# A change to a kernel

A Trainium2 kernel in raw Bass. Each change is traced through the code before it is run; then its result is given, and at the end why.

## The inputs

From the reference program:

~~~python
D_MODEL = 1024
BATCH = 1
SEQ = 256
DEPTH = 2
GRID_W = 64
CTX_LEN = 256
EPS = 1e-6
N_BRANCH = 4
BRANCH_W = 512
POOL_GROUPS = 4
POOL_GC = BRANCH_W // POOL_GROUPS
POOL_WINDOWS = (2, 4, 8, 16)
DIFF_HEADS = 4
DIFF_DH = 64
DIFF_DV = BRANCH_W // DIFF_HEADS
DIFF_QBLOCK = 128
ROPE_BASE = 10000.0
SGU_GROUPS = 4
SGU_GC = BRANCH_W // SGU_GROUPS
SGU_CHUNK = 128
NA_HEADS = 8
NA_DH = BRANCH_W // NA_HEADS
NA_WIN_R = 8
NA_WIN_C = 16
N_EXPERTS = 16
EC_CAPACITY = 2
D_EXPERT = 1024
COL_SIZES = (
    DIFF_HEADS * 2 * DIFF_DH,
    BRANCH_W,
    BRANCH_W,
    BRANCH_W,
    DIFF_HEADS * 2 * DIFF_DH,
    BRANCH_W,
    BRANCH_W,
    BRANCH_W,
    BRANCH_W,
    N_BRANCH * D_MODEL,
)
KV_COLS = sum(COL_SIZES[:4])
IN_COLS = sum(COL_SIZES)
kernel_name = "hybrid_gated_branch_dit_block"
_drawn_inputs = setup_inputs
def setup_inputs(seed: int = 0) -> dict:
    key = jax.random.key(seed)
    ks = jax.random.split(key, 24)
    nrm = lambda k, shape, s: jax.random.normal(k, shape, jnp.float32) * s
    D, L, E, F = D_MODEL, DEPTH, N_EXPERTS, D_EXPERT
    return {
        'x': nrm(ks[0], (BATCH, SEQ, D), 1.0),
        'c': nrm(ks[1], (BATCH, D), 1.0),
        'ctx': nrm(ks[2], (BATCH, CTX_LEN, D), 1.0),
        'c_ctx': nrm(ks[3], (D,), 1.0),
        'w_mod': nrm(ks[4], (L, D, 6 * D), 0.5 * D ** -0.5),
        'b_mod': nrm(ks[5], (L, 6 * D), 0.02),
        'norm1_g': 1.0 + nrm(ks[6], (L, D), 0.02),
        'norm2_g': 1.0 + nrm(ks[7], (L, D), 0.02),
        'w_in': nrm(ks[8], (L, D, IN_COLS), D ** -0.5),
        'pool_w': nrm(ks[9], (L, POOL_GROUPS, POOL_GC, POOL_GC), POOL_GC ** -0.5),
        'pool_scale': 1.0 + nrm(ks[10], (L, BRANCH_W), 0.1),
        'diff_lambda': nrm(ks[11], (L, 4, DIFF_DH), 0.1),
        'diff_subln_g': 1.0 + nrm(ks[12], (L, DIFF_DV), 0.02),
        'sgu_norm_g': 1.0 + nrm(ks[13], (L, BRANCH_W), 0.02),
        'sgu_w': nrm(ks[14], (L, SGU_GROUPS, SGU_CHUNK, SGU_CHUNK), SGU_CHUNK ** -0.5),
        'sgu_b': 1.0 + nrm(ks[15], (L, SGU_GROUPS, SGU_CHUNK), 0.1),
        'na_rpb': nrm(ks[16], (L, NA_HEADS, 2 * NA_WIN_R - 1, 2 * NA_WIN_C - 1), 0.1),
        'w_br': nrm(ks[17], (L, N_BRANCH, BRANCH_W, D), BRANCH_W ** -0.5),
        'w_out': nrm(ks[18], (L, D, D), D ** -0.5),
        'router_w': nrm(ks[19], (L, D, E), D ** -0.5),
        'moe_w1': nrm(ks[20], (L, E, D, F), D ** -0.5),
        'moe_w3': nrm(ks[21], (L, E, D, F), D ** -0.5),
        'moe_w2': nrm(ks[22], (L, E, F, D), F ** -0.5),
        'final_g': 1.0 + nrm(ks[23], (D,), 0.02),
    }
def setup_inputs(seed=0):
    import zlib
    import numpy as np
    out = dict(_drawn_inputs(seed))
    spreads = {}
    factors = {'norm1_g': 5.33,
     'norm2_g': 5.848,
     'diff_lambda': 3.451,
     'diff_subln_g': 8.0,
     'sgu_norm_g': 8.0,
     'sgu_b': 3.22,
     'na_rpb': 8.0,
     'final_g': 2.908}
    for name, (base, spread) in spreads.items():
        noise = np.random.default_rng([zlib.crc32(name.encode()), seed]).standard_normal(out[name].shape)
        drawn = base * np.exp(spread * noise) if base else spread * noise
        out[name] = __import__('jax').numpy.asarray(drawn.astype(out[name].dtype))
    for name, factor in factors.items():
        out[name] = (out[name] * factor).astype(out[name].dtype)
    return out
~~~

## The kernel

This version passes the check below. Parts that the changes do not touch are left out, as marked.

~~~python
import math
from contextlib import ExitStack
import numpy as np
import concourse.bass as bass
from concourse import mybir
D = 1024
T = 256
L = 2
GRID_W = 64
NBR = 4
E = 16
CAP = 2 * T // E
# ... lines 13 to 16 left out
KD = D // 128
MQ = 256
PQ = D // MQ
NEG = -1.0e30
NSLOT = 6
ESLOT = 6
EARLY_SLOTS = 3
EXTRA = (2, 3)
GROUPS = [("su", "f", 3584), ("sv", "t", 4096), ("pz", "f", 3072), ("dk", "f", 0), ("dv", "t", 512),
# ... lines 26 to 30 left out
NW = 4 * len(GROUPS)
NC_ALL = NW + NBR * KD + KD
MERGE_ORDER = (0, 2, 1, 3)
# ... lines 34 to 77 left out
        self.sem, self.per_layer = sem, per_layer
    def at(self, layer, count):
        return self.sem, sum(self.per_layer[:layer]) + count
# ... lines 81 to 127 left out
def tr_units(l):
    blocks = attention_blocks(l)
    nb = len(blocks)
    units = []
    for i in range(attention_slots(l)):
        if i >= 7 and (i - 7) % 4 == 0 and (i - 7) // 4 < nb // 8:
            units.append(dict(kind="o", g=(i - 7) // 4, by="act", slot=i))
        if 0 <= i - 1 < nb:
            units.append(dict(kind="p", b=i - 1, a=0, by="act", slot=i))
            if blocks[i - 1][0] == "na":
                units.append(dict(kind="p", b=i - 1, a=1, by="dve", slot=i))
    for t, u in enumerate(units):
        u["t"] = t
# ... lines 141 to 150 stand in the diff
    steps = []
    for n in range(2 * half):
        u = dict(n=n, p=n // KD, v=n % KD, att=[], mod=[])
# ... lines 154 to 160 stand in the diff
        steps.append(u)
    return steps
def unit_events(u):
    mods = [("mod", m) for m in u["mod"]]
    events = [("gates", 0)] + mods[:-1] + [("gates", 1)] + mods[-1:] + [("proj", None)]
    n, k, order = len(u["att"]), len(events), []
    for i, e in enumerate(events):
        order.append(e)
        order += [("att", u["att"][j]) for j in range(n) if (j + 1) * k // n - 1 == i]
    return order
def paired(v, k):
    return v.rearrange("t (j p r) -> t j r p", p=128, r=4)[:, k // 4, k % 4, :]
def build(nc, A, out):
# ... lines 174 to 179 left out
    with ctx:
        def sb(name, shape, dt=f32, where=ctx):
            return where.enter_context(nc.sbuf_tensor(name, shape, dt))
        def signal(name, *per_layer):
            return Signal(ctx.enter_context(nc.semaphore(name)), list(per_layer))
        def counter(name):
            return ctx.enter_context(nc.semaphore(name))
        ring_par = sb("ring_par", [128, 8192])
        ring = ring_par[:, 0:NSLOT * 1024].rearrange("p (a b) -> p a b", a=NSLOT)
# ... lines 189 to 193 left out
            arena_r = sb("arena_r", [128, 8, 2048], f32r, rounded)
            nab_r = sb("nab_r", [128, 8 * 6 * GRID_W], f32r, rounded)
# ... lines 196 to 221 left out
        PS = ctx.enter_context(nc.psum_tensor("PS", [128, 8, 512], f32))
# ... lines 223 to 227 left out
            return arena[:, i:i + n, :].rearrange("p a b -> p (a b)")
        region = {nm: unit_of(i).rearrange("p (a b) -> p a b", a=4)
                  for nm, i in (("pz", 0), ("dq", 1), ("su", 2), ("nq", 3), ("sv", 3), ("dk", 4), ("nk", 5),
# ... lines 231 to 240 stand in the diff
        htmp = unit_of(6).rearrange("p (a b) -> p a b", a=4)
        g2r = unit_of(7)[:, 0:D]
        xn = work[:, 0:8, :].rearrange("p (m a) b -> p m (a b)", m=4)
# ... lines 244 to 247 left out
        espace = [unit_of(0, 2), unit_of(2, 2), unit_of(4, 2), e_wr[:, :, :].rearrange("p a b -> p (a b)"),
                  e_h[:, 0:2, :].rearrange("p a b -> p (a b)"), e_h[:, 2:4, :].rearrange("p a b -> p (a b)")]
        xspace = [ring_par[:, 0:4096], ring_par[:, 4096:8192], x_work[:, 2 * D:2 * D + 4096]]
# ... lines 251 to 268 left out
        half = small[:, 12:16]
# ... lines 270 to 280 left out
        at = work[:, 4:6, :]
        on = work[:, 6, :]
# ... lines 283 to 286 left out
        loaded = [counter(f"slot_loaded{i}") for i in range(NSLOT)]
        late_loaded = [counter(f"late_loaded{i}") for i in range(KD - NSLOT)]
        e_loaded = [counter(f"expert_loaded{i}") for i in range(ESLOT)]
        e_freed = [counter(f"expert_freed{i}") for i in range(ESLOT)]
        extra_loaded = [counter(f"extra_loaded{i}") for i in range(max(EXTRA))]
        last_loaded = [counter(f"last_loaded{i}") for i in range(2)]
        extra_used = counter("extra_used")
        consts_loaded = counter("consts_loaded")
        x_loaded = counter("x_loaded")
        par_loaded = [counter(f"par_loaded{l}") for l in range(L)]
        bias_loaded = counter("bias_loaded")
        gate_bias_loaded = [counter(f"gate_bias_loaded{l}") for l in range(L)]
        bias_masked = signal("bias_masked", 1, 1)
        half_ready = counter("half_ready")
        cond_ready = counter("cond_ready")
        MOD0 = 2
        MODS = [len(mod_steps(l)[0]) + len(mod_steps(l)[1]) + len(late_mod(l)) for l in range(L)]
        MS = [MOD0 + MODS[0], MODS[1]]
        mod_step = signal("mod_step", *[KD * n for n in MS])
# ... lines 306 to 332 left out
        WU = [w_units(l) for l in range(L)]
# ... lines 334 to 336 left out
        w_dve = signal("w_dve", *[n["dve"] for _, n in WU])
# ... lines 338 to 346 left out
        BL = [attention_blocks(l) for l in range(L)]
        NB = [len(b) for b in BL]
        TU = [tr_units(l) for l in range(L)]
        scores = signal("scores", *NB)
# ... lines 351 to 354 left out
        at_act = signal("at_act", *[n["act"] for _, n in TU])
        at_dve = signal("at_dve", *[n["dve"] for _, n in TU])
        pv = signal("pv", *NB)
        NG = [n // 4 for n in NB]
        o_square = signal("o_square", *[n // 2 for n in NG])
        o_ss = signal("o_ss", *[n // 2 for n in NG])
        o_rstd = signal("o_rstd", *[n // 2 for n in NG])
        o_norm = signal("o_norm", *NG)
        NM = NBR * KD
        projs = signal("projs", NM, NM)
        sigs = signal("sigs", NM, NM)
# ... lines 366 to 375 stand in the diff
        mix_sum = signal("mix_sum", *[2 * n for n in NT])
        mix_gated = signal("mix_gated", *[2 * n for n in NT])
# ... lines 378 to 398 left out
        GE = [128 // (CAP * streams(l)) for l in range(L)]
# ... lines 400 to 427 left out
        def e_place(l, n, first):
            if first and ESLOT <= n < ESLOT + EXTRA[l]:
                return n - ESLOT, None, None
            if not first or n >= ESLOT:
                n -= EXTRA[l]
            return None, n % ESLOT, n // ESLOT
        def uses(l, s):
            return len(range(s, 6 * E - EXTRA[l], ESLOT))
        def in_halves(l, s):
            return sum(e_place(l, 5 * GE[l] + g, False)[1] == s for g in range(GE[l]))
        def loaded_before(l, s):
            return sum(uses(m, s) - in_halves(m, s) for m in range(l))
        def freed_before(l, s):
            return sum(uses(m, s) + 1 for m in range(l))
        MERGE = [merge_steps(l) for l in range(L)]
        items, item_at = [], {}
        def item(kind, l, idx, release):
# ... lines 445 to 453 stand in the diff
            for k in range(KD):
                mod_item(0, n, k)
        for l in range(L):
            for q in range(NW + 2):
                item("chunk", l, q, w_lo.at(l, q + 1))
            done = MOD0 if l == 0 else 0
            for u in MERGE[l]:
                for m_, k in u["mod"][:-1]:
                    mod_item(l, done + m_, k)
                item("chunk", l, NW + u["n"] + 2, w_lo.at(l, NW + u["n"] + 3))
# ... lines 464 to 470 stand in the diff
                for k in range(NSLOT):
                    mod_item(l, done + MODS[l] - 1, k)
        def mod_of(l, n):
# ... lines 474 to 477 left out
            first, second = mod_steps(l)
            return (first + second + late_mod(l))[n]
# ... lines 480 to 485 left out
            order = tr_banks(l)
            return [(s, kp, order.index((s, kp))) for kp in range(4) for s in range(2)]
# ... lines 488 to 494 stand in the diff
            return 2 * NT[l] - 4
        def comb_bank(l, j, h):
# ... lines 497 to 506 left out
        def _(sync):
# ... lines 508 to 513 left out
            def load_items(lo, hi):
                for n in range(lo, hi):
                    kind, l, idx, _ = items[n]
                    if n >= NSLOT:
                        sync.wait_ge(*items[n - NSLOT][3])
                    dst = ring[:, n % NSLOT, :]
                    if kind == "mod":
                        ml, part = mod_of(l, idx // KD)
                        src = w_mod_v[ml, :, idx % KD, part * D:(part + 1) * D]
                    elif kind == "br":
                        p, v = idx // KD, idx % KD
                        src = w_br_v[l, MERGE_ORDER[p], :, :, v * 128:(v + 1) * 128]
                        dst = dst[:, 0:512].rearrange("p (k n) -> p k n", k=4)
                    elif idx < NW:
                        _, form, c = GROUPS[idx // 4]
                        ch = idx % 4
                        if form == "f":
                            src = w_in_v[l, :, :, c + ch * 128:c + (ch + 1) * 128]
                            dst = dst.rearrange("p (k n) -> p k n", k=KD)
                        else:
                            src = w_in_v[l, :, 2 * ch:2 * ch + 2, c:c + 512]
                            dst = dst.rearrange("p (k n) -> p k n", k=2)
                    elif idx < NW + NM:
                        n_ = idx - NW
                        c = GATE_COL + MERGE_ORDER[n_ // KD] * D + (n_ % KD) * 128
                        src = w_in_v[l, :, :, c:c + 128]
                        dst = dst.rearrange("p (k n) -> p k n", k=KD)
                    else:
                        src = w_out_v[l, idx - NW - NM]
                    sync.dma_start(dst, src).then_inc(loaded[n % NSLOT], 16)
                    if n in gates_out:
                        store_gates(*gates_out[n])
                    if n in gates_back:
                        spread_gates(*gates_back[n])
            def load_late(l):
                sync.wait_ge(*projs.at(l, NM))
                ml, part = mod_of(l, MS[l] - 1)
                for k in range(NSLOT, KD):
                    sync.dma_start(late_w[:, k - NSLOT, :],
                                   w_mod_v[ml, :, k, part * D:(part + 1) * D]).then_inc(late_loaded[k - NSLOT], 16)
            def store_gates(l, n):
                ml, part = mod_of(l, n)
                sync.wait_ge(*mod_part.at(l, n + 1))
                for s in range(streams(ml)):
                    sync.dma_start(gate_store[ml, part // 3, s, :, :], modp[s::32, n % 2, :]).then_inc(gate_stored.sem, 16)
            def spread_gates(l, n):
                ml, part = mod_of(l, n)
# ... lines 561 to 566 stand in the diff
                    if part == 2:
                        sync.dma_start(g1b[:, s, :], row(s, 128)).then_inc(gate_loaded.sem, 16)
                    else:
                        n_ = 128 // NS
                        sync.dma_start(g2r[s * n_:(s + 1) * n_, :], row(s, n_)).then_inc(gate_loaded.sem, 16)
            gates_out, gates_back = {}, {}
            for n, (kind, l, idx, _) in enumerate(items):
                if kind == "mod" and idx % KD == KD - 1 and mod_of(l, idx // KD)[1] % 3 == 2:
                    end = max(m for m, it in enumerate(items) if it[1] == l)
# ... lines 576 to 586 left out
            for l in range(L):
                end = max(n for n, it in enumerate(items) if it[1] == l) + 1
                late = end - NSLOT * len(late_mod(l))
                load_items(at_item, late)
                at_item = end
                G = GE[l]
# ... lines 593 to 595 left out
                def load_slot(i, n, first):
                    _, s, turn = e_place(l, n, first)
                    sync.wait_ge(e_freed[s], i * G + (freed_before(l, s) + 1 + turn))
                    sync.dma_start(espace[s], rows_of(i, n)).then_inc(e_loaded[s], 16)
                def load_extra(n):
                    e = n - ESLOT
                    if e == 0:
                        for m in range(end - NSLOT, end):
                            sync.wait_ge(*items[m][3])
                    elif e == 1:
                        sync.wait_ge(*shift_logits.at(l, 1))
                    else:
                        sync.wait_ge(*pv.at(l, NB[l]))
                        sync.wait_ge(*m_lo.at(l, KD))
                    sync.dma_start(xspace[e], rows_of(0, n)).then_inc(extra_loaded[e], 16)
                def load_last():
                    for g0 in range(0, G, 2):
                        for hh in range(2):
                            for g in (g0, g0 + 1):
                                n = 5 * G + g
                                _, s, turn = e_place(l, n, False)
                                if hh == 0:
                                    sync.wait_ge(e_freed[s], (NP[l] - 1) * G + (freed_before(l, s) + 1 + turn))
                                cols_ = slice(hh * 2048, (hh + 1) * 2048)
                                sync.dma_start(espace[s][:, cols_], rows_of(NP[l] - 1, n)[:, cols_])\
# ... lines 621 to 640 stand in the diff
                    for n in range(6 * G):
                        load_slot(i, n, False)
                for n in range(5 * G):
                    load_slot(NP[l] - 1, n, False)
                load_last()
                sync.wait_ge(extra_used, sum(EXTRA[:l + 1]))
            sync.wait_ge(e_freed[3], freed_before(L, 3))
            sync.dma_start(fin_gain, A["final_g"]).then_inc(consts_loaded, 16)
            out_v = out.rearrange("o (m p) d -> p (o m) d", p=128)
            for m in range(2):
                sync.wait_ge(fin_act, m + 1)
                sync.wait_ge(fin_dve, m + 1)
                sync.dma_start(out_v[:, m, :], fin_out[:, m * D:(m + 1) * D]).then_inc(out_stored, 16)
            sync.wait_ge(out_stored, 32)
        @block.tensor
        def _(pe):
            def mm(o, a, b, first, last):
                return nc.tensor.matmul(o, a, b, start=first, stop=last)
            def take(key):
                slot, use = item_at[key]
                pe.wait_ge(loaded[slot], 16 * (use + 1))
                return ring[:, slot, :]
            def three(o, wh, wl, ah, al, first, last, weights_move):
                if weights_move:
                    mm(o, ah, wh, first, False)
                    mm(o, ah, wl, False, False)
                    return mm(o, al, wh, False, last)
                mm(o, wh, ah, first, False)
                mm(o, wh, al, False, False)
                return mm(o, wl, ah, False, last)
            def mod_post(l, n):
# ... lines 672 to 682 left out
                elif part % 3 == 1 or (l == 0 and n < MOD0):
                    i.then_inc(mod_cols.sem, 1)
            def mod_chunk(l, n, k):
# ... lines 686 to 692 stand in the diff
                        pe.wait_ge(*mod_part.at(l, n))
                    if l == 0 and n == MOD0:
                        pe.wait_ge(*mod_ready.at(0, 1))
# ... lines 696 to 699 left out
                for j in range(PQ):
                    if mod_of(l, n)[1] in (3, 4):
                        dst = o[32 * j:32 * j + 32, :].rearrange("q (p c) -> q p c", c=2)
                        src = by_fours[:, j // 2, j % 2, :, :]
                    else:
                        dst, src = o[32 * j:32 * j + 32, :], w[:, j * MQ:(j + 1) * MQ]
                    i = nc.tensor.matmul(dst, cond[:, k, :], src,
                                         start=(k == 0), stop=(k == KD - 1),
                                         tile_position=(0, 32 * j), skip_group_check=True)
# ... lines 709 to 729 left out
            for l in range(L):
                NS = streams(l)
# ... lines 732 to 736 left out
                def free(bank):
                    if bank in held:
                        o = held[bank]
                        pe.wait_ge(*own(o, w_act, w_dve).at(l, o["nth"]))
# ... lines 741 to 821 left out
                def values(b):
# ... lines 823 to 825 left out
                    if b % 4 == 0 and g >= 1:
                        pe.wait_ge(*o_norm.at(l, g))
                    mine = [u for u in tr if u["kind"] == "p" and u["b"] == b]
                    for u in mine:
                        pe.wait_ge(*own(u, at_act, at_dve).at(l, u["nth"]))
# ... lines 831 to 842 left out
                    i.then_inc(pv.sem, 1)
                def turn_out(u):
                    pe.wait_ge(*o_norm.at(l, u["g"] + 1))
# ... lines 846 to 850 left out
                def attention(slot):
                    if slot == 0:
                        pe.wait_ge(*w_act.at(l, counts["act"]))
                        pe.wait_ge(*w_dve.at(l, counts["dve"]))
# ... lines 855 to 865 left out
                for u in MERGE[l]:
                    n, j, v = u["n"], NW + u["n"], u["v"]
                    for what, arg in unit_events(u):
                        if what == "gates":
# ... lines 870 to 873 left out
                            for k in range(arg * KD // 2, (arg + 1) * KD // 2):
                                i = three(PS[:, 5, 0:tok], wr[:, j % 2, 0, k * 128:(k + 1) * 128],
                                          wr[:, j % 2, 1, k * 128:(k + 1) * 128], hTr[:, 0, k, 0:tok],
                                          hTr[:, 1, k, 0:tok], k == 0, k == KD - 1, False)
                            if arg == 1:
                                i.then_inc(chunk_sum.sem, 1)
                        elif what == "proj":
# ... lines 881 to 897 stand in the diff
                            attention(arg)
                        else:
                            m_, k = arg
# ... lines 901 to 903 left out
                pe.wait_ge(*projs.at(l, NM))
                pe.wait_ge(*pv.at(l, nb))
                for s in range(EARLY_SLOTS):
                    pe.sem_inc(e_freed[s], 1)
                def output(k, m):
                    j = NW + NM + k
                    for n in range(2):
                        if k == 0 and 2 * m + n == 6:
                            pe.wait_ge(*gated.at(l, NM))
# ... lines 913 to 919 left out
                for k in range(KD - 2):
                    pe.wait_ge(*w_lo.at(l, NW + NM + k + 1))
# ... lines 922 to 924 left out
                pe.wait_ge(*w_lo.at(l, NW + NM + KD - 1))
# ... lines 926 to 928 left out
                pe.wait_ge(*w_lo.at(l, NW + NM + KD))
# ... lines 930 to 937 left out
                for s in range(EARLY_SLOTS, ESLOT):
                    pe.sem_inc(e_freed[s], 1)
# ... lines 940 to 1004 left out
                def gather(i):
                    when(sel_ready, NS, NS, i)
                    for h in range(2):
                        for j in range(2):
                            for s in range(NS):
                                m = 2 * s + j
                                ins = nc.tensor.matmul(PS[s * W:(s + 1) * W, 6 + h, :], selp[:, m * W:(m + 1) * W],
                                                       xn[:, at_tile(m), h * 512:(h + 1) * 512], start=(j == 0), stop=(j == 1),
                                                       tile_position=(0, s * W))
                        ins.then_inc(gathered.sem, 1)
                def turn_tokens(i):
                    for bk, copied in enumerate((tok_act, tok_dve)):
                        when(copied, 1, 1, i)
                        for k4 in range(4):
                            ins = nc.tensor.transpose(PS[:, 2 + bk, k4 * 128:(k4 + 1) * 128],
                                                      paired(toks, 4 * bk + k4), ident)
                        ins.then_inc(xs_made.sem, 1)
                def turn_weights(i):
                    when(selg_ready, NS, NS, i)
                    for j in range(2):
                        ins = nc.tensor.transpose(PS[:, 6, j * 128:(j + 1) * 128], selg[:, j, :], ident)
                    ins.then_inc(combT_made.sem, 1)
                def turn_hidden(i):
                    when(hid_ready, 2, 2, i)
                    for bk in range(2):
                        for k4 in range(4):
                            k = 4 * bk + k4
                            ins = nc.tensor.transpose(PS[:, bk, k4 * 128:(k4 + 1) * 128],
                                                      paired(hid, k), ident)
                        ins.then_inc(hidT_made.sem, 1)
                def expert(i, first, last, w, between=None):
                    bank, done_ = ((0, h1_sum), (2, h3_sum), (4, y_sum))[w]
                    src = xsT if w < 2 else hidT
                    n = 2 * G * w
                    for j in range(2):
# ... lines 1040 to 1067 stand in the diff
                    extra, s, _ = e_place(l, n - 1, first)
                    pe.sem_inc(e_freed[s] if extra is None else extra_used, 1)
                def combine(i, j):
                    when(combT_ready, 1, 1, i)
                    for h in range(2):
                        if j == 0:
                            when(y_ready, 2, h + 1, i)
                        elif NS == 2:
# ... lines 1076 to 1108 left out
        def _(act):
# ... lines 1110 to 1113 left out
            def high(l, j):
# ... lines 1115 to 1117 left out
                act.wait_ge(loaded[slot], 16 * (use + 1))
# ... lines 1119 to 1167 left out
            for l in range(L):
                NS = streams(l)
# ... lines 1170 to 1177 left out
                for u in units:
# ... lines 1179 to 1197 left out
                    if u["name"] in ("su", "sv"):
                        nc.scalar.activation(o, bank[:, 0:w], ACT.Gelu_apprx_tanh).then_inc(w_act.sem, 1)
# ... lines 1200 to 1202 left out
                    elif u["name"] == "dq":
                        nc.scalar.activation(o, bank[:, 0:w], ACT.Copy, scale=0.125).then_inc(w_act.sem, 1)
                    else:
                        nc.scalar.activation(o, bank[:, 0:w], ACT.Copy).then_inc(w_act.sem, 1)
                blocks, nb = BL[l], NB[l]
                tr, tr_n = TU[l]
                def attention(i_):
                    for u in tr:
                        if u["slot"] == i_ and u["kind"] == "o":
# ... lines 1212 to 1214 left out
                            nc.scalar.activation(region["dq"][:, :, s * T + qt * 128:s * T + (qt + 1) * 128],
                                                 PS[:, 2 + u["t"] % 2, :].rearrange("p (a b) -> p a b", a=4),
                                                 ACT.Copy, scale=subg).then_inc(at_act.sem, 1)
                    if i_ < nb:
# ... lines 1219 to 1224 left out
                        for a in range(2):
                            ins = nc.scalar.activation(p_t[:, i_ % 2, a, 0:nk], PS[:, a, 0:nk], ACT.Exp,
                                                       bias=nmx[:, i_ % 2, a:a + 1],
                                                       accum_out=rs[:, i_ % 2, a:a + 1])
                        ins.then_inc(exps.sem, 1)
                    for u in tr:
                        if u["slot"] == i_ and u["by"] == "act" and u["kind"] == "p":
# ... lines 1232 to 1235 left out
                            if readers:
                                act.wait_ge(*pv.at(l, readers[-1] + 1))
                            nc.scalar.activation(at[:, u["t"] % 2, 0:nkt * 128], PS[:, 2 + u["t"] % 2, 0:nkt * 128],
                                                 ACT.Copy).then_inc(at_act.sem, 1)
                    g = (i_ - 5) // 4
                    if (i_ - 5) % 4 == 0 and 0 <= g < NG[l] and blocks[4 * g][0] == "diff":
                        act.wait_ge(*pv.at(l, 4 * g + 4))
# ... lines 1243 to 1245 left out
                    elif (i_ - 5) % 4 == 0 and 0 <= g < NG[l]:
                        _, s, qt, _ = blocks[4 * g]
                        act.wait_ge(*pv.at(l, 4 * g + 4))
                        nc.scalar.activation(region["nq"][:, :, s * T + qt * 128:s * T + (qt + 1) * 128],
# ... lines 1250 to 1259 stand in the diff
                    if n >= NM:
# ... lines 1261 to 1276 stand in the diff
                            act.wait_ge(*chunk_sum.at(l, NW + n + 1))
                            if n >= 2:
                                act.wait_ge(*merged.at(l, n - 1))
# ... lines 1280 to 1289 stand in the diff
                    nc.scalar.activation(hTr[:, 0, k, 0:tok], mT[l][:, k, :], ACT.Copy, scale=0.5).then_inc(m_hi.sem, 1)
                if l == 0:
# ... lines 1292 to 1294 left out
                for k in range(2, KD):
                    high(l, NW + NM + k)
                def turned_copy(m):
                    act.wait_ge(*turned_x.at(l, 2 * m + 1))
                    nc.scalar.activation(xT[:, at_tile(m), 0:512], PS[:, 2 * m, :], ACT.Copy).then_inc(turned_act.sem, 1)
# ... lines 1300 to 1309 left out
                nc.scalar.activation(rconst[:, 0:NT[l], :], PS[:, 0, 0:rows].rearrange("p (m e) -> p m e", e=2 * E),
                                     ACT.Copy).then_inc(shift_copied.sem, 1)
# ... lines 1312 to 1323 left out
                def token_copy(i):
                    when(gathered, 2, 1, i)
                    nc.scalar.activation(toks[:, 0:512], PS[:, 6, :], ACT.Copy).then_inc(tok_act.sem, 1)
                def pack(i, last):
# ... lines 1328 to 1338 left out
                    nc.scalar.activation(combT[:, :, :].rearrange("p a b -> p (a b)"), PS[:, 6, 0:256],
                                         ACT.Copy).then_inc(combT_ready.sem, 1)
# ... lines 1341 to 1351 left out
        def _(pool):
# ... lines 1353 to 1378 left out
            for l in range(L):
                NS = streams(l)
# ... lines 1381 to 1436 left out
        def _(dve):
# ... lines 1438 to 1521 left out
            for l in range(L):
                NS = streams(l)
# ... lines 1524 to 1601 left out
                def probabilities(i_):
                    g = (i_ - 6) // 4
                    if (i_ - 6) % 4 == 0 and 0 <= g < NG[l] and blocks[4 * g][0] == "diff":
                        dve.wait_ge(*o_rstd.at(l, g + 1))
                        nc.vector.tensor_tensor(on.rearrange("p (a b) -> p a b", a=4),
                                                PS[:, 4, :].rearrange("p (a b) -> p a b", a=4),
                                                orstd.unsqueeze(2).broadcast_to([128, 4, 128]), ALU.mult)\
                            .then_inc(o_norm.sem, 1)
                    b = i_ - 1
                    if 0 <= b < nb:
# ... lines 1612 to 1623 left out
                        else:
                            r_ = rr[:, b % 2, 0:2]
                            step(nc.vector.reciprocal(r_, rs[:, b % 2, :]))
                            for a in range(2):
                                ins = nc.vector.tensor_scalar(p_t[:, b % 2, a, 0:nk], p_t[:, b % 2, a, 0:nk], r_[:, a:a + 1],
                                                              None, ALU.mult)
                            ins.then_inc(probs.sem, 1)
                def attention(i_):
                    if i_ < nb:
                        kind, s, qt, h = blocks[i_]
                        nk = 2 * T if s == 0 else T
                        dve.wait_ge(*scores.at(l, i_ + 1))
# ... lines 1636 to 1644 left out
                    for u in tr:
# ... lines 1646 to 1649 left out
                        dve.wait_ge(*pv.at(l, u["b"]))
# ... lines 1651 to 1653 left out
                    if (i_ - 5) % 4 == 0 and 0 <= g < NG[l] and blocks[4 * g][0] == "diff":
                        if g >= 1:
                            t_o = [u["t"] for u in tr if u["kind"] == "o" and u["g"] == g - 1][0]
                            dve.wait_ge(*tr_made.at(l, t_o + 1))
                        dve.wait_ge(*o_square.at(l, g + 1))
                        nc.vector.reduce_sum(oss, on.rearrange("p (a b) -> p a b", a=4), axis=AX.X)\
# ... lines 1660 to 1666 stand in the diff
                def projection_low(n):
# ... lines 1668 to 1675 stand in the diff
                    dve.wait_ge(*m_hi.at(l, k + 1))
                    nc.vector.scalar_tensor_tensor(out=hTr[:, 1, k, 0:tok], in0=mT[l][:, k, :], scalar=0.5,
                                                   in1=hTr[:, 0, k, 0:tok].bitcast(f32), op0=ALU.mult,
                                                   op1=ALU.subtract).then_inc(m_lo.sem, 1)
# ... lines 1680 to 1690 stand in the diff
                            attention(arg)
                        elif what == "proj":
                            if n == NM - 1:
# ... lines 1694 to 1696 left out
                            dve.wait_ge(*projs.at(l, n + 1))
                            first = u["p"] == 0
                            dst = mT[l][:, v, :] if first else sgt[:, n % 2, 0:tok]
# ... lines 1700 to 1708 left out
                        elif what == "mod":
                            m_, k = arg
                            if k == 0 and m_ == len(mod_steps(l)[0]):
                                mod_columns(l, l, 1, 3 if l == 0 else 1)
                                if l + 1 < L:
                                    mod_columns(l, l + 1, 0, 3)
# ... lines 1715 to 1724 stand in the diff
                    low(l, NW + NM + k)
                dve.wait_ge(*mod_ready.at(*MODULATED[2 + l]))
                rw = par[:, P_RW:P_RW + KD * E].rearrange("p (k e) -> p k e", k=KD)
                for s in range(NS):
                    ins = nc.vector.tensor_tensor(rwm[:, s, 0:KD * E].rearrange("p (k e) -> p k e", k=KD), rw, modA[:, 1, s, :].unsqueeze(2).broadcast_to([128, KD, E]),
                                                  ALU.mult)
                ins.then_inc(rw_scaled.sem, 1)
# ... lines 1732 to 1773 left out
                ins.then_inc(aff_ready.sem, 1)
                RE = NS * E
# ... lines 1776 to 1928 left out
~~~

## The check

Each version is built for the chip and then run in the instruction-level simulator with its race detector on. The run must end, and the outputs must be finite and agree with the reference within bounds. A version can fail by a data race, a semaphore race, a deadlock, NaN or inf, wrong values, a read of memory that it has not written, or a refusal by the build. The simulator fills memory that was never written with NaN and refuses most reads of bytes that still belong to an earlier tile.

## Change 1, to the kernel above

~~~diff
--- before.py
+++ after.py
@@ -141,10 +141,10 @@
     return by_engine(units)
 def mod_steps(l):
     first = [(l, 3), (l, 4)] + ([(l + 1, 0), (l + 1, 1)] if l + 1 < L else [])
-    second = [(l, 2)] if l == 0 else [(l, 2), (l, 5)]
+    second = [(l, 2)]
     return first, second
 def late_mod(l):
-    return [(l, 5)] if l == 0 else []
+    return [(l, 5)]
 def merge_steps(l):
     first, second = mod_steps(l)
     half, slots = NBR * KD // 2, attention_slots(l)
@@ -154,7 +154,7 @@
         if n < half:
             u["att"] = list(range(n * slots // half, (n + 1) * slots // half))
         todo, start, at_ = (first, 0, n) if n < half else (second, len(first), n - half)
-        spread = half if n < half else half * len(second) // 2
+        spread = half if n < half else half // 2
         u["mod"] = [(start + t // KD, t % KD)
                     for t in range(at_ * KD * len(todo) // spread, (at_ + 1) * KD * len(todo) // spread)
                     if t < KD * len(todo)]
@@ -231,10 +231,11 @@
                                 ("dv", 6), ("nv", 7))}
         branches = unit_of(0, 4).rearrange("p (i k t) -> p i k t", i=NBR, k=4)
         nab = nab_all[:, :].rearrange("p (h n) -> p h n", h=8)
-        split_hi = {1: 4, 3: 5}
+        split_hi = {2: 4, 1: 5, 3: 4}
         br_hi_of = {i: arena_r[:, u, :].rearrange("p (k t) -> p k t", k=4) for i, u in split_hi.items()}
         br_lo_of = {i: arena_r[:, i, :].rearrange("p (k t) -> p k t", k=4) for i in split_hi}
-        wbr = nab_r[:, 0:2048].rearrange("p (a b c) -> p a b c", a=2, b=2)
+        wbr_early = arena_r[:, 6, :].rearrange("p (a b c) -> p a b c", a=2, b=2)
+        wbr_late = nab_r[:, 0:2048].rearrange("p (a b c) -> p a b c", a=2, b=2)
         x_flat = x[:, :, :].rearrange("p a b -> p (a b)")
         mT = [x_flat[:, :].rearrange("p (k t) -> p k t", k=KD), x_flat[:, 2 * D:].rearrange("p (k t) -> p k t", k=KD)]
         g1b = unit_of(6).rearrange("p (a b) -> p a b", a=2)
@@ -366,10 +367,11 @@
         gated = signal("gated", NM, NM)
         merged = signal("merged", NM, NM)
         HALF = NM // 2
-        branch_hi = signal("branch_hi", 8, 8)
-        branch_lo = signal("branch_lo", 8, 8)
-        wbr_hi = signal("wbr_hi", NM - HALF, NM - HALF)
-        wbr_lo = signal("wbr_lo", NM - HALF, NM - HALF)
+        SPLIT = KD
+        branch_hi = signal("branch_hi", 12, 12)
+        branch_lo = signal("branch_lo", 12, 12)
+        wbr_hi = signal("wbr_hi", NM - SPLIT, NM - SPLIT)
+        wbr_lo = signal("wbr_lo", NM - SPLIT, NM - SPLIT)
         m_hi = signal("m_hi", KD, KD)
         m_lo = signal("m_lo", KD, KD)
         x_back = counter("x_back")
@@ -445,9 +447,11 @@
             item_at[kind, l, idx] = (len(items) % NSLOT, len(items) // NSLOT)
             items.append((kind, l, idx, release))
         def branch_items(n):
-            if n < HALF - 1:
+            if n < SPLIT - 1:
                 return [n]
-            return [n, n + 1] if n == HALF - 1 else [m for m in (n + 1,) if m < NM]
+            return [n, n + 1] if n == SPLIT - 1 else [m for m in (n + 1,) if m < NM]
+        def wbr(n):
+            return (wbr_early if n < HALF else wbr_late)[:, n % 2, :, :]
         def mod_item(l, n, k):
             item("mod", l, KD * n + k, mod_step.at(l, KD * n + k + 1))
         for n in range(MOD0):
@@ -464,7 +468,7 @@
                 for m_, k in u["mod"][-1:]:
                     mod_item(l, done + m_, k)
                 for n in branch_items(u["n"]):
-                    item("br", l, n, projs.at(l, n + 1) if n < HALF else wbr_lo.at(l, n - HALF + 1))
+                    item("br", l, n, projs.at(l, n + 1) if n < SPLIT else wbr_lo.at(l, n - SPLIT + 1))
             for k in range(2, KD):
                 item("chunk", l, NW + NM + k, w_lo.at(l, NW + NM + k + 1))
             for n in range(len(late_mod(l))):
@@ -488,7 +492,7 @@
         def mod_bank(l, n):
             if l == 0 and n < MOD0:
                 return 6
-            return 5 if l == 0 and n == MS[0] - 1 else 7
+            return 5 if n == MS[l] - 1 else 7
         def logits_bank(l):
             return 2 if NT[l] == 4 else 4
         def pool_adds(l):
@@ -561,6 +565,7 @@
                 NS = streams(ml)
                 sync.wait_ge(*gate_stored.at(l, 16 * NS * (1 + part // 3)))
                 sync.wait_ge(*pv.at(l, NB[l]))
+                sync.wait_ge(*projs.at(l, HALF))
                 def row(s, copies):
                     return gate_store[ml, part // 3, s, :, :].rearrange("j n -> (j n)").partition_broadcast(copies)
                 for s in range(NS):
@@ -621,20 +626,16 @@
                                     .then_inc(last_loaded[hh], 16)
                 for n in range(EARLY_SLOTS):
                     load_slot(0, n, True)
-                if late < end:
-                    load_items(late, end)
-                    load_late(l)
-                else:
+                if EXTRA[l] > 2:
                     load_extra(ESLOT + 2)
-                    load_extra(ESLOT)
+                load_items(late, end)
+                load_late(l)
                 for n in range(EARLY_SLOTS, ESLOT):
                     load_slot(0, n, True)
-                if late < end:
-                    load_extra(ESLOT)
+                load_extra(ESLOT)
                 load_extra(ESLOT + 1)
-                if late < end:
-                    store_gates(l, MS[l] - 1)
-                    spread_gates(l, MS[l] - 1)
+                store_gates(l, MS[l] - 1)
+                spread_gates(l, MS[l] - 1)
                 for n in range(ESLOT + EXTRA[l], 6 * G):
                     load_slot(0, n, True)
                 with sync.Fori(1, NP[l] - 1) as i:
@@ -686,7 +687,7 @@
                 if ("mod", l, KD * n + k) in item_at:
                     w = take(("mod", l, KD * n + k))
                 else:
-                    pe.wait_ge(late_loaded[k - NSLOT], 16)
+                    pe.wait_ge(late_loaded[k - NSLOT], 16 * (l + 1))
                     w = late_w[:, k - NSLOT, :]
                 if k == 0:
                     if n:
@@ -881,17 +882,17 @@
                             if n:
                                 pe.wait_ge(*gated.at(l, n))
                             b = MERGE_ORDER[u["p"]]
-                            if n < HALF:
+                            if n < SPLIT:
                                 br = take(("br", l, n))
                             else:
-                                pe.wait_ge(*wbr_lo.at(l, n - HALF + 1))
-                                pe.wait_ge(*branch_lo.at(l, 4 * (u["p"] - 1)))
+                                pe.wait_ge(*wbr_lo.at(l, n - SPLIT + 1))
+                                pe.wait_ge(*branch_lo.at(l, 4 * u["p"]))
                             for k in range(4):
                                 c = slice(k * 128, (k + 1) * 128)
-                                if n < HALF:
+                                if n < SPLIT:
                                     i = mm(PS[:, 6, 0:tok], br[:, c], branches[:, b, k, 0:tok], k == 0, k == 3)
                                 else:
-                                    i = three(PS[:, 6, 0:tok], wbr[:, n % 2, 0, c], wbr[:, n % 2, 1, c],
+                                    i = three(PS[:, 6, 0:tok], wbr(n)[:, 0, c], wbr(n)[:, 1, c],
                                               br_hi_of[b][:, k, 0:tok], br_lo_of[b][:, k, 0:tok], k == 0, k == 3, False)
                             i.then_inc(projs.sem, 1)
                         elif what == "att":
@@ -1040,28 +1041,29 @@
                         if j == 1 and between is not None:
                             between()
                         halves = last and w == 2 and j == 1
-                        for g in range(G):
-                            extra, s, turn_ = e_place(l, n + g, first)
-                            if extra is not None:
-                                pe.wait_ge(extra_loaded[extra], 16 * (1 if extra >= EXTRA[0] else l + 1))
-                            elif not halves:
-                                pe.wait_ge(e_loaded[s], i * (16 * G) + 16 * (loaded_before(l, s) + turn_ + 1))
-                        for kk in range(4):
-                            k = 4 * j + kk
-                            if halves and kk % 2 == 0:
-                                pe.wait_ge(last_loaded[kk // 2], 16 * sum(GE[:l + 1]))
-                            for h in range(2):
-                                for g in range(G):
-                                    extra, s, _ = e_place(l, n + g, first)
-                                    space = espace[s] if extra is None else xspace[extra]
-                                    for st in range(NS):
-                                        r = st * W + g * CAP
-                                        ins = nc.tensor.matmul(
-                                            PS[r:r + CAP, bank + h, :], src[:, k, r:r + CAP],
-                                            space[:, kk * D + h * 512:kk * D + (h + 1) * 512],
-                                            start=(k == 0), stop=(k == KD - 1), tile_position=(0, r))
-                                    if kk == 3 and h == 1 and not (j == 1 and g == G - 1):
-                                        ins.then_inc(e_freed[s] if extra is None else extra_used, 1)
+                        for two in range(0, G, 2):
+                            for g in (two, two + 1):
+                                extra, s, turn_ = e_place(l, n + g, first)
+                                if extra is not None:
+                                    pe.wait_ge(extra_loaded[extra], 16 * (1 if extra >= EXTRA[0] else l + 1))
+                                elif not halves:
+                                    pe.wait_ge(e_loaded[s], i * (16 * G) + 16 * (loaded_before(l, s) + turn_ + 1))
+                            for kk in range(4):
+                                k = 4 * j + kk
+                                if halves and kk % 2 == 0:
+                                    pe.wait_ge(last_loaded[kk // 2], 16 * (sum(GE[:l]) + two + 2))
+                                for h in range(2):
+                                    for g in (two, two + 1):
+                                        extra, s, _ = e_place(l, n + g, first)
+                                        space = espace[s] if extra is None else xspace[extra]
+                                        for st in range(NS):
+                                            r = st * W + g * CAP
+                                            ins = nc.tensor.matmul(
+                                                PS[r:r + CAP, bank + h, :], src[:, k, r:r + CAP],
+                                                space[:, kk * D + h * 512:kk * D + (h + 1) * 512],
+                                                start=(k == 0), stop=(k == KD - 1), tile_position=(0, r))
+                                        if kk == 3 and h == 1 and not (j == 1 and g == G - 1):
+                                            ins.then_inc(e_freed[s] if extra is None else extra_used, 1)
                         n += G
                     ins.then_inc(done_.sem, 1)
                     when(done_, 1, 1, i)
@@ -1250,10 +1252,16 @@
                                              PS[:, 4, :].rearrange("p (a b) -> p a b", a=4)[:, :, ::-1], ACT.Copy)\
                             .then_inc(o_norm.sem, 1)
                 def branch_high(t):
-                    b, k = MERGE_ORDER[2 + t // 4], t % 4
-                    act.wait_ge(*pv.at(l, nb))
-                    act.wait_ge(*at_act.at(l, tr_n["act"]))
-                    act.wait_ge(*o_norm.at(l, NG[l]))
+                    b, k = MERGE_ORDER[1 + t // 4], t % 4
+                    if t < 4:
+                        act.wait_ge(*w_dve.at(l, counts["dve"]))
+                        act.wait_ge(*scores.at(l, nb // 2))
+                    else:
+                        act.wait_ge(*pv.at(l, nb))
+                        act.wait_ge(*at_act.at(l, tr_n["act"]))
+                        act.wait_ge(*o_norm.at(l, NG[l]))
+                        if t >= 8:
+                            act.wait_ge(*projs.at(l, HALF))
                     nc.scalar.activation(br_hi_of[b][:, k, 0:tok], branches[:, b, k, 0:tok], ACT.Copy)\
                         .then_inc(branch_hi.sem, 1)
                 def projection_high(n):
@@ -1261,16 +1269,18 @@
                         return
                     slot, use = item_at["br", l, n]
                     act.wait_ge(loaded[slot], 16 * (use + 1))
-                    if n >= HALF + 2:
+                    if n >= SPLIT + 2:
                         act.wait_ge(*projs.at(l, n - 1))
-                    nc.scalar.activation(wbr[:, n % 2, 0, :], ring[:, slot, 0:512], ACT.Copy).then_inc(wbr_hi.sem, 1)
+                    act.wait_ge(*pv.at(l, nb // 2 if n < HALF else nb))
+                    nc.scalar.activation(wbr(n)[:, 0, :], ring[:, slot, 0:512], ACT.Copy).then_inc(wbr_hi.sem, 1)
                 for u in MERGE[l]:
                     n = u["n"]
                     if n == HALF:
-                        for t in range(4):
+                        for t in range(4, 8):
                             branch_high(t)
-                        projection_high(HALF)
-                    for what, arg in unit_events(u):
+                    for e, (what, arg) in enumerate(unit_events(u)):
+                        if n == SPLIT - 1 and e < 4:
+                            branch_high(e)
                         if what == "att":
                             attention(arg)
                         elif what == "gates" and arg == 1:
@@ -1280,10 +1290,10 @@
                             nc.scalar.activation(sgt[:, n % 2, 0:tok], PS[:, 5, 0:tok], ACT.Tanh, scale=0.5)\
                                 .then_inc(sigs.sem, 1)
                             high(l, NW + n + 2)
-                    if n >= HALF:
+                    if n >= SPLIT - 1:
                         projection_high(n + 1)
                     if HALF <= n < HALF + 4:
-                        branch_high(4 + n - HALF)
+                        branch_high(8 + n - HALF)
                 for k in range(KD):
                     act.wait_ge(*merged.at(l, NM - KD + k + 1))
                     act.wait_ge(*chunk_sum.at(l, NW + NM))
@@ -1660,7 +1670,7 @@
                             .then_inc(o_ss.sem, 1)
                 done = MOD0 if l == 0 else 0
                 def branch_low(t):
-                    b, k = MERGE_ORDER[2 + t // 4], t % 4
+                    b, k = MERGE_ORDER[1 + t // 4], t % 4
                     dve.wait_ge(*branch_hi.at(l, t + 1))
                     nc.vector.tensor_tensor(br_lo_of[b][:, k, 0:tok], branches[:, b, k, 0:tok],
                                             br_hi_of[b][:, k, 0:tok].bitcast(f32), ALU.subtract).then_inc(branch_lo.sem, 1)
@@ -1668,8 +1678,8 @@
                     if n >= NM:
                         return
                     slot, _ = item_at["br", l, n]
-                    dve.wait_ge(*wbr_hi.at(l, n - HALF + 1))
-                    nc.vector.tensor_tensor(wbr[:, n % 2, 1, :], ring[:, slot, 0:512], wbr[:, n % 2, 0, :].bitcast(f32),
+                    dve.wait_ge(*wbr_hi.at(l, n - SPLIT + 1))
+                    nc.vector.tensor_tensor(wbr(n)[:, 1, :], ring[:, slot, 0:512], wbr(n)[:, 0, :].bitcast(f32),
                                             ALU.subtract).then_inc(wbr_lo.sem, 1)
                 EARLY = 4
                 def merged_low(k):
@@ -1680,11 +1690,12 @@
                 for u in MERGE[l]:
                     n, v = u["n"], u["v"]
                     if n == HALF:
-                        for t in range(4):
+                        for t in range(4, 8):
                             branch_low(t)
-                        projection_low(HALF)
                     events = unit_events(u)
-                    for (what, arg), after in zip(events, events[1:] + [(None, None)]):
+                    for e, ((what, arg), after) in enumerate(zip(events, events[1:] + [(None, None)])):
+                        if n == SPLIT - 1 and e < 4:
+                            branch_low(e)
                         if after[0] == "att":
                             probabilities(after[1])
                         if what == "att":
@@ -1715,10 +1726,10 @@
                             if k == KD - 1:
                                 mod_out(l, done + m_)
                     low(l, NW + n + 2)
-                    if n >= HALF:
+                    if n >= SPLIT - 1:
                         projection_low(n + 1)
                     if HALF <= n < HALF + 4:
-                        branch_low(4 + n - HALF)
+                        branch_low(8 + n - HALF)
                 for k in range(EARLY, KD):
                     merged_low(k)
                 for k in range(2, KD):
~~~

### Trace

1. The hunks, in order.
 - `mod_steps`/`late_mod`/`spread`: layer 1's part 5 moves from merge steps to the late slot.
 - Views: `split_hi` {2:4, 1:5, 3:4}; `wbr_early` on arena unit 6, `wbr_late` on `nab_r`.
 - Signals: `branch_hi/lo` 12, `wbr_hi/lo` NM-8; SPLIT=KD=8.
 - `branch_items`, release of "br" items: boundary 16 becomes 8; `wbr(n)` is new and picks `wbr_early` for n < HALF, else `wbr_late`.
 - `mod_bank`: 5 for the last mod of either layer.
 - `spread_gates`: extra wait on `projs` HALF.
 - Sync queue after the merge: both layers now load late items, `load_late`, and store and spread the gate.
 - `late_loaded` wait becomes 16*(l+1).
 - PE projection: three-term form from n=8.
 - PE `expert`: g is walked in pairs, and the `last_loaded` count changes.
 - ACT/DVE: `branch_high`/`branch_low`, `projection_high`/`projection_low` rescheduled.

2. Mod counts. Layer 0: first 4 parts, second 1, late 1, so MODS=6 and MS[0]=8, as before. Layer 1: 2+1+1=4, and the old code gave 2+2=4. `spread` is 8: with one part, step 16 takes t=0, step 19 t=3, step 23 t=7, and step 24 stops on `t < KD*len(todo)`. All eight chunks of part 2 are issued once. Closed.

3. Late weights. `late_loaded[k-NSLOT]` gets one +16 per layer, so 16 in layer 0 and 32 in layer 1. Both layers load k=6 and 7 once each, after `projs.at(l, NM)`. The two increments lie a whole layer apart, and PE has consumed the first before layer 1's projections exist. The count agrees. Where `late_w` lives is left out.

4. Arena units. Could hi(2) on unit 4 destroy "dk" while it is read? `branch_high(t<4)` waits `scores` nb//2; `nb // 8` diff output groups and the use of `blocks[4*g][0] == "diff"` from g=0 show the diff blocks first, so dk has no reader after that count. hi(3) reuses unit 4 for t>=8 after `projs` HALF, by when n=8..15 (b=2) have finished. hi(1) on unit 5 (nk) waits `pv` nb. These memory hazards close.

5. `wbr_early` is unit 6 ("dv"). `projection_high` waits `pv` nb//2 for n<16, when dv has been read. The other user is `g1b`, filled by the part 2 gate; `spread_gates` now waits `projs` HALF, which retires the last reader, n=15. Part 2's chunks run at n>=16, so the sync queue is not waiting on a projection that it must still feed. `wbr_late` waits `pv` nb. Slots alternate by n%2, with `projs.at(l, n-1)` before reuse: n=10 waits projs 9, the completion of n=8. Closed.

6. Counts for PE. n=8: `wbr_lo` 1 and `branch_lo` 4*1=4; n=16: `wbr_lo` 9 and `branch_lo` 8; n=31: `wbr_lo` 24 and 12. Producers give 24 and 12. Agreed.

7. Could the early split block ACT? At n=7, `branch_high(0)` runs before event 0 and waits for scores 16 in layer 0 (32 blocks, inferred from two streams). Block 15's scores reuse banks 0 and 1, so they need ACT's slot 14. Whether slot 14 lies in step 6 or 7 depends on `attention_slots`: with 34 slots, 7*34//16=14, so slot 14 comes after the wait; with 36, 7*36//16=15, and ACT has passed it. With 36 slots, step 7 also reaches slot 17, where the visible waits (`pv` 4g+4 at slot 4g+5) place the values of block 15. That function is left out, so this remains a possible hang, not a finding.

8. Sync queue after the merge. For layer 1, `load_extra(8)` waits `m_lo` KD, which needs merged results only; the w_out items precede the late items in `items`, and were loaded before `late`. `load_extra(6)` waits the releases of the last six ring items, now the late mods, which precede it on the queue. No cycle is seen.

9. `mod_bank` 5 in layer 1: the gate bank has no gate chunk after n=31, and layer 0 used the same bank at the same point. The PE waits around it in lines 696 to 699 are left out; nothing printed contradicts it.

10. Expert loop, G=2 in layer 0 (CAP=32, two streams), G=4 in layer 1. For each PSUM row group, k still ascends from 0 to 7 over j and kk; only different g are reordered, and they occupy different partition ranges. Each g increments `e_freed` once. The `n+g` indices are unchanged. Accumulation is intact.

11. `last_loaded`. The old PE wait asked for `16 * sum(GE[:l + 1])`: 32, then 96, that is, every DMA issued so far on that semaphore. The new one asks `16 * (sum(GE[:l]) + two + 2)`. Layer 0: 32, still everything. Layer 1: two=0 asks 64, two=2 asks 96. `load_last` issues, on `last_loaded[0]`, g=0 and 1 (g0=0) and then g=2 and 3 (g0=2), each `.then_inc(last_loaded[hh], 16)`.

12. Does anything hold g=2 and 3 back until PE has passed 64? Their only waits are on `e_freed`. For n=22, `e_place` gives 22-3=19: slot 1, turn 3. The previous use is place 13, n=16, freed in w=2, j=0, first pair. For n=23: place 20, slot 2, freed by n=17, the same pair. Those increments come before j=1 on PE, so before its wait for 64. Sync never waits for completion of g=0 or 1.

13. Four DMAs can therefore be in flight on `last_loaded[0]` while PE waits for 64 from a base of 32. The DMA page of the Trainium skill says completion is not FIFO per issuing engine, and that a count shared by two DMAs in flight can be filled by the later one's early engine completions; it asks for one semaphore per in-flight slot. So the 32 that PE needs may come partly from g=2 and 3 while the halves of g=0 or 1 are still landing. `last_loaded[1]` has the same fault. The `elif not halves` branch skips the per-slot `e_loaded` wait, so nothing else covers those bytes.

14. Weighing. The memory reuse of units 4, 5 and 6 closes on the printed waits. The slot arithmetic of step 7 may hang, depending on an unprinted number. The partial `last_loaded` wait in layer 1 is unordered on every schedule, by the printed lines alone. The forecast is a semaphore race at `last_loaded` in layer 1's last expert pass, with a hang in layer 0's merge as the rival.

Verdict before the run: it fails with a semaphore race (chance of passing: 14 in 100).

### Result

The version failed with a semaphore race.

~~~text
SemaphoreRace: PE (I-9118) waits for semaphore $123 last_loaded0 >= 64, which can be met by SP (I-1048) (incremented it to 48), SP (I-1050) (incremented it to 64) and also by SP (I-1054) (incremented it to 80), SP (I-1056) (incremented it to 96): on hardware the wait may pass after either.
~~~

## Trying a fix

Step 13 found it. Layer 1's pair `two=0` waits for 64 on `last_loaded0`; I-1048 and I-1050 should supply it, but I-1054 and I-1056, the next pair's loads, share the counter. Each pair and half needs its own counter, including the unreported `last_loaded[1]`.

~~~diff
--- before.py
+++ after.py
@@ -291,5 +291,5 @@
         e_freed = [counter(f"expert_freed{i}") for i in range(ESLOT)]
         extra_loaded = [counter(f"extra_loaded{i}") for i in range(max(EXTRA))]
-        last_loaded = [counter(f"last_loaded{i}") for i in range(2)]
+        last_loaded = [counter(f"last_loaded{i}") for i in range(4)]
         extra_used = counter("extra_used")
         consts_loaded = counter("consts_loaded")
@@ -624,5 +624,5 @@
                                 cols_ = slice(hh * 2048, (hh + 1) * 2048)
                                 sync.dma_start(espace[s][:, cols_], rows_of(NP[l] - 1, n)[:, cols_])\
-                                    .then_inc(last_loaded[hh], 16)
+                                    .then_inc(last_loaded[g0 + hh], 16)
                 for n in range(EARLY_SLOTS):
                     load_slot(0, n, True)
@@ -1052,5 +1052,5 @@
                                 k = 4 * j + kk
                                 if halves and kk % 2 == 0:
-                                    pe.wait_ge(last_loaded[kk // 2], 16 * (sum(GE[:l]) + two + 2))
+                                    pe.wait_ge(last_loaded[two + kk // 2], 32 * sum(two < g_ for g_ in GE[:l + 1]))
                                 for h in range(2):
                                     for g in (two, two + 1):
~~~

Indices 0 and 1 serve the first pair with waits of 32 and then 64; indices 2 and 3 serve layer 1's second pair with 32. Each wait asks for every increment issued on its counter so far, and no load order changes. Two more semaphores should fit, though the total is not printed. The main remaining risk is a second fault, such as a bank 5 wait in left-out lines; the reported wait being so late in layer 1 makes an earlier hang unlikely. Chance of passing: 85 in 100.

The patched version passed the check.

The pass confirms that four counters, with a full total asked of each, remove the reported race and expose no second fault. The patched version was not run on a chip. The patch cures the fault: a later pair's loads can no longer fill the count for an earlier pair. It keeps the walk in pairs and the overlap of their loads, and gives up two more semaphores. No run tested the mend of the second halves alone.

## Why change 1 failed

The rule comes from the message and from the DMA page of the Trainium skill: completions are not FIFO, and a count that covers only some of the DMAs in flight on a semaphore does not say which of them landed. Before the change, one wait asked for every DMA issued so far on its semaphore, `16 * sum(GE[:l + 1])`, so no later load could stand in for a missing one.

A chip could be harmed: by that page PE may read half-landed weights (not run).

The trace in hindsight. The forecast was right; steps 11 to 13 decided it, and their numbers recount. Step 8, "needs merged results only", is false: `load_extra(8)` also waits `pv.at(l, NB[l])`, and `m_lo` follows `m_hi`, which waits `chunk_sum.at(l, NW + NM)`. Step 10, "Each g increments `e_freed` once", is false: extra places increment `extra_used` instead. Step 5, "The other user is `g1b`", is false: `htmp` is also a view of `unit_of(6)`, and its accesses are left out. None of these touches the finding.

Step 7 rested on the left-out `attention_slots`. The patched version has the same split code, so its possible hang does not occur in the simulator. Step 9 rested on left-out waits; the same pass found no fault there.

To carry over. When a wait for all DMAs on one semaphore is cut into waits for some of them, check each later DMA on that semaphore. Its increment is safe if it is ordered after the wait, or after the increments that the wait counts. If it is ordered after neither, the partial count does not prove that the counted data landed.
